# A change to a kernel

A Trainium2 kernel in raw Bass. Each change is traced through the code before it is run; then its result is given, and at the end why.

## The inputs

From the reference program:

~~~python
D_MODEL = 1024
BATCH = 1
SEQ = 512
DEPTH = 1
D_MIX = 2 * D_MODEL
D_POOL = D_MIX // 2
D_MLSTM = D_MIX - D_POOL
POOL_WINDOWS = (2, 4, 8, 16)
N_POOL_GROUPS = len(POOL_WINDOWS)
POOL_GROUP_DIM = D_POOL // N_POOL_GROUPS
N_HEADS = 4
HEAD_DIM = D_MLSTM // N_HEADS
QKV_BLOCK = 4
N_QKV_BLOCKS = D_MLSTM // QKV_BLOCK
CONV_WIDTH = 5
CHUNK = 128
N_DIRS = 2
EPS = 1e-6
NEG_INF = -1e30
DEPTH_2 = 2
N_MIXERS = 2
HEAD_DIM_2 = 64
ROPE_THETA = 10000.0
NORM_EPS = 1e-6
NSA_HEADS = 16
NSA_KV_HEADS = 4
CMP_LEN = 32
CMP_STRIDE = 16
CMP_HIDDEN = 256
SLC_LEN = 64
SLC_TOPK = 16
WIN_LEN = 512
FORCE_BONUS = 1e4
SLC_Q_CHUNK = 16
NSA_IN_DIM = NSA_HEADS * HEAD_DIM_2 + 6 * NSA_KV_HEADS * HEAD_DIM_2 + 3 * NSA_HEADS
SWA_HEADS = 16
SWA_KV_HEADS = 2
SWA_WINDOW = 128
SWA_IN_DIM = SWA_HEADS * HEAD_DIM_2 + 2 * SWA_KV_HEADS * HEAD_DIM_2
Q_BLOCK = 128
D_FF = 2816
CONV_WIDTH_2 = 3
N_A = (DEPTH_2 + 1) // 2
N_B = DEPTH_2 // 2
_drawn_inputs = setup_inputs
def setup_inputs(seed=0):
    out = dict(first_inputs(seed))
    for name, value in second_inputs(seed + 1).items():
        if name != "x":
            out[name + "_2"] = value
    return out
def setup_inputs(seed=0):
    import zlib
    import numpy as np
    out = dict(_drawn_inputs(seed))
    spreads = {}
    factors = {'conv_b': 3.187,
     'nsa_cmp_pe_2': 6.799,
     'nsa_gate_b_2': 3.787,
     'swa_b_qkv_2': 2.982,
     'swa_sinks_2': 59.28,
     'swa_b_o_2': 23.921,
     'ffn_conv_b_2': 3.977,
     'norm_mix_2': 6.056,
     'norm_ffn_2': 2.712,
     'norm_final_2': 7.768}
    for name, (base, spread) in spreads.items():
        noise = np.random.default_rng([zlib.crc32(name.encode()), seed]).standard_normal(out[name].shape)
        drawn = base * np.exp(spread * noise) if base else spread * noise
        out[name] = __import__('jax').numpy.asarray(drawn.astype(out[name].dtype))
    for name, factor in factors.items():
        out[name] = (out[name] * factor).astype(out[name].dtype)
    return out
~~~

## The kernel

This version passes the check below. Parts that the changes do not touch are left out, as marked.

~~~python
from contextlib import ExitStack
import numpy as np
import concourse.bass as bass
from concourse import mybir
F32 = mybir.dt.float32
F32R = mybir.dt.float32r
BF16 = mybir.dt.bfloat16
ALU = mybir.AluOpType
ACT = mybir.ActivationFunctionType
AX = mybir.AxisListType
P = 128
S = 512
NT = S // P
# ... lines 14 to 16 left out
HEADS = 4
HD = 256
# ... lines 19 to 36 left out
W0, T0, _w, _t = {}, {}, 0, 0
# ... lines 38 to 86 left out
NSA_UNITS = [(c, 1 if i >= 2 else 2, m, i) for i in range(NT) for c in range(0, 8, 1 if i >= 2 else 2) for m in range(2)]
# ... lines 88 to 90 left out
def two_tiles(v):
    return sum(1 for c, pairs, m, i in SWA_UNITS[:v + 1] if i >= 1)
# ... lines 93 to 97 left out
        self.eng, self.sem, self.n, self.off = eng, sem, 0, 0
# ... lines 99 to 102 left out
    def wait(self, n=None):
        self.eng.wait_ge(self.sem, self.off + (self.n if n is None else n))
def build(nc, a):
    with ExitStack() as ctx:
        def sb(name, shape, dt=F32):
            return ctx.enter_context(nc.sbuf_tensor("sb_" + name, shape, dt))
        def sem(name):
            return ctx.enter_context(nc.semaphore(name))
# ... lines 111 to 125 left out
        PS = ctx.enter_context(nc.psum_tensor("ps", [P, 8, S], F32))
# ... lines 127 to 144 left out
        H = carve(o_u, NT, 1024)
# ... lines 146 to 150 left out
        V1 = carve(o_v, NT, HEADS, 257)
# ... lines 152 to 157 left out
        PW = [carve(o_b, 1280), carve(o_b + 1280, 1280)]
# ... lines 159 to 180 left out
        CO = carve(o1, KT, S)
# ... lines 182 to 184 left out
        PT_ = carve(o1 + 10240, 2, 2, S)
# ... lines 186 to 200 left out
        SIDE = carve(o2 + 1024, 2, P)
# ... lines 202 to 209 left out
        four = lambda at: small[:, at:at + 16].rearrange("p (v h r) -> p v h r", h=2, r=2)
# ... lines 211 to 233 left out
        freed = sem("freed")
# ... lines 235 to 254 left out
        m_bc, s_mm1, wd_ready, w_exp, p_ready, num_mm, den_ready, fwd_out, bwd_out = (
            sem(x) for x in ("m_bc", "s_mm1", "wd_ready", "w_exp", "p_ready", "num_mm", "den_ready", "fwd_out",
# ... lines 257 to 265 left out
            sem(x) for x in ("xb_ready", "hid_mm", "hid_ready", "cmp_mm", "cmp_ready"))
        cs_mm, cs_arg, cs_exp, cs_norm, cs_t, cs_tout, cs_o, cs_out = (
            sem(x) for x in ("cs_mm", "cs_arg", "cs_exp", "cs_norm", "cs_t", "cs_tout", "cs_o", "cs_out"))
        s_mm, nmax, p_exp, pt_mm, pt_d, pt_a, w_ready, w_copied, o_mm, o_done, merged = (
            sem(x) for x in ("s_mm", "nmax", "p_exp", "pt_mm", "pt_d", "pt_a", "w_ready", "w_copied",
                             "o_mm", "o_done", "merged"))
# ... lines 272 to 278 stand in the diff
        rstd_spread, rstd_copied, sq_pairs = sem("rstd_spread"), sem("rstd_copied"), sem("sq_pairs")
        block = ctx.enter_context(nc.Block())
        def psum(bank, n=S):
            return PS[:, bank, 0:n]
        def xst(name):
            return X0[name]
# ... lines 285 to 313 left out
        def _(pool):
            nc.gpsimd.memset(ones[:], 1.0).then_inc(zero_set, 1)
            nc.gpsimd.memset(eps, EPS).then_inc(zero_set, 1)
            nc.gpsimd.memset(place_w, 0.0).then_inc(zero_set, 1)
            step = Steps(pool, o_step)
            def attention_out(stage, units, v0, swa):
                pool.wait_ge(tile_used, W0[stage])
                if not swa:
# ... lines 322 to 328 stand in the diff
                    pool.wait_ge(o_mm, v - 1)
                    nc.gpsimd.tensor_tensor(PT_[:, v % 2, 1].rearrange("p (s r q) -> p s r q", s=2, q=P),
                                            PTW[v % 2].rearrange("p (r q) -> p r q", q=P).unsqueeze(1).broadcast_to([P, 2, 2, P]),
                                            SIDE.unsqueeze(2).broadcast_to([P, 2, 2, P]), ALU.mult).then_inc(pt_p, 1)
                if swa:
                    sides(0)
                    sides(1)
                for u in range(groups):
                    if swa:
                        sides(u + 2)
                    c, pairs, m, i = units[n * u]
                    t = TO[u % 2][0][:, 0:pairs]
                    at = slice(P * i, P * (i + 1))
                    pool.wait_ge(o_done, v0 + n * u + 1)
                    if not swa:
                        step.mark(nc.gpsimd.tensor_tensor(t, t, CO[:, c:c + pairs, at], ALU.add))
# ... lines 345 to 348 left out
                    for r in range(pairs):
                        step.mark(nc.gpsimd.tensor_copy(XH[:, c + r, at], t[:, r]))
                        step.wait()
                        nc.gpsimd.tensor_tensor(XL[:, c + r, at], t[:, r], XH[:, c + r, at].bitcast(F32), ALU.subtract
# ... lines 353 to 362 left out
            def gated(js):
                for j in js:
# ... lines 365 to 367 left out
            for w in range(1, NW):
                if w == W0["nsa_o"] + 2:
                    attention_out("nsa_o", NSA_UNITS, 0, False)
                if w == W0["swa_o"] + 2:
                    attention_out("swa_o", SWA_UNITS, len(NSA_UNITS), True)
                if w == W0["swa_o"] + 1:
                    continue
# ... lines 375 to 385 left out
                if w == W0["swa"] + 6:
                    pool.wait_ge(freed, T0["swa"] + 2)
                    step.mark(nc.gpsimd.tensor_copy(KS[:, 1], KS[:, 0]))
                    step.wait()
                    nc.gpsimd.memset(KS[:, 1].rearrange("p (t k) -> p t k", k=P)[:, :, 0], 0.0).then_inc(k_cut, 1)
                pool.wait_ge(hi_made, w)
                if w == GATES:
                    nc.gpsimd.tensor_tensor(WH[:, w % SPL, :, DH:DH + 3 * HQ], raw[:, w % RAW, :, 0:3 * HQ],
                                            WH[:, w % SPL, :, 0:3 * HQ].bitcast(F32), ALU.subtract).then_inc(tile_split, 1)
                    continue
# ... lines 396 to 407 left out
        def _(act):
# ... lines 409 to 472 left out
            act.wait_ge(tile_used, W0["wo_pool"])
# ... lines 474 to 476 left out
            for j in range(KT):
                act.wait_ge(xl_ready, X0["wo_pool"] + j + 1)
# ... lines 479 to 505 left out
            def decay(h, j):
                act.wait_ge(wd_ready, 2 * (h + 1))
                for d in range(2):
                    n = 8 * h + 2 * j + d
                    if n >= 8:
                        act.wait_ge(p_ready, n - 7)
# ... lines 512 to 523 left out
            for h in range(HEADS - 1):
# ... lines 525 to 528 left out
                if h == HEADS - 2:
# ... lines 530 to 532 left out
                    for n in range(12):
                        hh = H[:, n % NT, HD * (n // NT):HD * (n // NT + 1)]
                        nc.scalar.activation(hh, hh, ACT.Identity, scale=rv[:, n:n + 1], bias=mb[:, n:n + 1]).then_inc(xhat, 1)
# ... lines 536 to 543 left out
            def gated_high(k):
                if k < KT - 1:
                    act.wait_ge(x_free, x_left("wo_pool", k))
# ... lines 547 to 558 left out
            def two_squares(k):
                act.wait_ge(freed, T0["wo_m"] + k + 1)
# ... lines 561 to 569 left out
            times_gain(lambda k: (freed, T0["wo_m"] + k + 1), "g_mix0", "wo_m", range(KT - 1))
            two_squares(KT - 2)
            times_gain(lambda k: (freed, T0["wo_m"] + KT), "g_mix0", None, [KT - 1])
# ... lines 573 to 583 left out
            def compressed_tokens(tokens):
                for n in tokens:
                    for hh in range(2):
                        half, to = slice(DH * hh, DH * hh + DH), slice(DH * (n % 2), DH * (n % 2) + DH)
                        tok = VC[half].rearrange("p j (c x) -> p j x c", x=CLEN // 2)
                        out = XB[1][to, n // 2].rearrange("p (j h) c -> p h j c", h=2)
                        nc.scalar.activation(out[:, hh, :, 0:CMP], tok[:, :, n % 16, n // 16:n // 16 + CMP], ACT.Identity,
                                             bias=cols[half, COLS["pe_v"] + n:COLS["pe_v"] + n + 1]).then_inc(xv_ready, 1)
            def hidden(kv, n):
                act.wait_ge(hid_mm, n)
                nc.scalar.activation(HID[kv], PS[:, 2 + kv, 0:2 * P].rearrange("p (a b c) -> p a b c", a=2, b=NG),
                                     ACT.Gelu_apprx_tanh).then_inc(hid_ready, 1)
            for j in range(4, 16):
                high(W0["nsa"] + j + 2)
                if j == 4:
                    act.wait_ge(freed, T0["nsa"] + 2)
# ... lines 600 to 608 left out
            def c_tout(i):
                act.wait_ge(cs_t, i + 1)
                if i >= 2:
                    act.wait_ge(cs_o, 2 * (i - 1))
                nc.scalar.copy(PTC[i % 2], psum(6).rearrange("p (g t) -> p g t", g=NG)).then_inc(cs_tout, 1)
            def c_out(i, halves=range(2)):
                for gp in halves:
                    act.wait_ge(cs_o, 2 * i + gp + 1)
                    nc.scalar.copy(CO[:, 4 * gp:4 * gp + 4, P * i:P * (i + 1)], psum(4 + gp).rearrange("p (c t) -> p c t", t=P)
                                   ).then_inc(cs_out, 1)
            def values_out(n):
                act.wait_ge(tok_t, n + 2)
                g = 2 * (n % 2)
                nc.scalar.copy((VS, VW)[n // 2][:, :, g:g + 2, 0:DH], psum(7).rearrange("p (t g d) -> p t g d", t=NT, d=DH)
                               ).then_inc(tok_out, 1)
# ... lines 624 to 631 left out
            values_out(0)
# ... lines 633 to 635 left out
            values_out(1)
            c_tout(1)
            c_out(0)
            c_exp(3)
            values_out(2)
            c_out(1)
            c_tout(2)
            high(W0["nsa_o"] + 1)
            c_out(2)
            c_tout(3)
            def attention(units, v0, swa, last_query=None):
                def exps(v):
                    c, pairs, m, i = units[v - v0]
                    n, row = (P + 1, 2 * P) if swa else (P * (i + 1), P * (i + 1))
                    if v >= 2:
                        act.wait_ge(pt_mm, 2 * (v - 1))
                    for hh in range(2):
                        act.wait_ge(nmax, 2 * v + hh + 1)
                        for r in range(pairs):
                            ins = nc.scalar.activation(PE_[:, v % 2, hh, n * r:n * (r + 1)],
                                                       PS[:, 2 + 2 * (v % 2) + hh, row * r:row * r + n], ACT.Exp,
                                                       bias=nmr[:, v % 4, hh, r:r + 1],
                                                       accum_out=sums[:, v % 4, hh, r:r + 1])
                        ins.then_inc(p_exp, 1)
                def evac(v):
                    c, pairs, m, i = units[v - v0]
                    n = P * pairs * (1 if swa else i + 1)
                    act.wait_ge(pt_mm, 2 * v + 2)
                    if v >= 2:
                        act.wait_ge(o_mm, v - 1)
                    nc.scalar.copy(PTW[v % 2] if swa and i >= 1 else PT_[:, v % 2, 1, 0:n], psum(7, n)).then_inc(pt_a, 1)
                def copy_weight(v):
                    c, pairs, m, i = units[v - v0]
                    act.wait_ge(o_mm, v + 1)
                    if v >= 2:
                        act.wait_ge(o_done, v - 1)
# ... lines 672 to 687 stand in the diff
                        last_query(1)
                copy_weight(last - 1)
            def residual_squares(stage, q):
                done = lambda k: (freed, T0[stage] + k + 1)
                for k in range(KT - 1):
                    high(W0[stage] + k + 2)
# ... lines 694 to 729 left out
            attention(NSA_UNITS, 0, False)
            residual_squares("nsa_o", 3)
            times_gain(lambda k: (freed, T0["nsa_o"] + k + 1), "g_ffn0", "nsa_o")
# ... lines 733 to 745 left out
            def add_bias(j):
                if j in (0, 9):
                    act.wait_ge(freed, T0["swa"] + j + 1)
                    b, bias = TB[:, j // 9], col("b_v") if j == 0 else col("b_q", 7)
                else:
                    act.wait_ge(q_scaled, j)
                    b, bias = psum(BANK[T0["swa"] + j]), col("b_k") if j == 1 else col("b_q", j - 2)
# ... lines 753 to 771 left out
            attention(SWA_UNITS, len(NSA_UNITS), True, last_query)
            residual_squares("swa_o", 5)
            times_gain(lambda k: (freed, T0["swa_o"] + k + 1), "g_ffn1", "swa_o")
# ... lines 775 to 783 left out
            nc.scalar.activation(tok_std, PS[:, 4:8, 0], ACT.Sqrt, scale=1.0 / D, bias=eps).then_inc(std_ready, 1)
# ... lines 785 to 793 left out
        def _(dve):
            step = Steps(dve, dve_step)
            def split_rest(x, gain, order=range(KT), at=0):
                for n, k in enumerate(order):
                    dve.wait_ge(xh_ready, X0[x] + at + n + 1)
# ... lines 799 to 849 left out
            def set_up(j):
                if j == 1:
                    dve.wait_ge(consts_in, 16 * 13)
                if 1 <= j <= 3:
                    nc.vector.tensor_tensor(
                        BD[j - 1], wqkv[:, j - 1].unsqueeze(2).broadcast_to([P, KT, 32, 4]),
                        bdm.unsqueeze(1).unsqueeze(3).broadcast_to([P, KT, 32, 4]), ALU.mult).then_inc(bd_ready, 1)
# ... lines 857 to 942 left out
            nc.vector.tensor_tensor(A[0:64], PS[0:64, 6, :], F[0:64], ALU.subtract).then_inc(a_ready, 1)
# ... lines 944 to 950 left out
            add_residual("wo_pool", tiles=range(2))
            offs = [[0, 512, 896, 1152], [0, 128, 384, 768]]
            def nearest(h):
                for d in range(2):
# ... lines 955 to 957 left out
                    nc.vector.tensor_tensor(WD[:, d], psum(6 + d).rearrange("p (j t) -> p j t", j=NT),
                                            masks[:, d].unsqueeze(1).broadcast_to([P, NT, P]), ALU.add).then_inc(wd_ready, 1)
            def products(h, js):
                if h >= 1:
                    dve.wait_ge(num_mm, 8 * h)
                for j in js:
                    dve.wait_ge(s_mm1, NT * h + j + 1)
                    for d in range(2):
# ... lines 966 to 968 left out
                        nc.vector.scalar_tensor_tensor(PW[d][:, offs[d][j]:offs[d][j] + hi_ - lo_], PS[:, 2 + j, lo_:hi_],
                                                       float(HD) ** -0.5, WE[:, n % 8, 0:hi_ - lo_], ALU.mult, ALU.mult
                                                       ).then_inc(p_ready, 1)
# ... lines 972 to 976 left out
            def head_out(h):
                for i in range(NT):
# ... lines 979 to 981 left out
                    dve.wait_ge(num_mm, 8 * h + 2 * i + 2)
# ... lines 983 to 1009 left out
            add_residual("wo_pool", tiles=range(2, 4))
# ... lines 1011 to 1024 left out
                    add_residual("wo_pool", tiles=[4 + h])
# ... lines 1026 to 1032 left out
            for n in range(12, 16):
                hh = H[:, n % NT, HD * (n // NT):HD * (n // NT + 1)]
                nc.vector.tensor_scalar(hh, hh, mv[:, n, 0:1], rv[:, n:n + 1], ALU.subtract, ALU.mult).then_inc(xhat_last, 1)
            add_residual("wo_pool", tiles=[KT - 2])
# ... lines 1037 to 1049 left out
            add_residual("wo_pool", tiles=[KT - 1])
# ... lines 1051 to 1080 left out
            def compressed_tokens(groups):
                pe0 = COLS["pe_k"]
                for g in groups:
# ... lines 1084 to 1086 left out
                    for par in range(2):
                        for mh in range(2):
                            ins = nc.vector.tensor_tensor(
                                XB[0][DH * par:DH * par + DH, 8 * mh:8 * mh + 8, g, 0:CMP],
                                tok[:, par, :, mh:mh + CMP],
                                pe[:, par, 8 * mh:8 * mh + 8].unsqueeze(2).broadcast_to([DH, 8, CMP]), ALU.add)
                            ins.then_inc(xb_ready, 1)
            t0 = T0["nsa"]
# ... lines 1095 to 1109 left out
            def compressed_keys():
                dve.wait_ge(cmp_mm, 1)
                for odd in range(2):
                    q = slice(DH * odd, DH * odd + DH)
                    nc.vector.tensor_copy(BDK[q, :, CP * odd:CP * odd + CP],
                                          PS[q, 2, 2 * P:3 * P].rearrange("p (g o c) -> p g o c", g=2, o=2)[:, :, odd]
                                          ).then_inc(cmp_ready, 1)
            def compressed_values():
                dve.wait_ge(cmp_mm, 2)
                for r in range(4):
                    q = slice(32 * r, 32 * r + 32)
                    nc.vector.tensor_copy(BDV[q, :, r, :], PS[q, 4, 0:2 * P].rearrange("p (g d) -> p g d", g=2)[:, :, 0:DH]
# ... lines 1122 to 1129 left out
            def c_arg(i):
                s_ = PS[:, 2:4, :].rearrange("p a (r c) -> p a r c", c=P)[:, :, :, 0:2 * CP]
# ... lines 1132 to 1135 left out
                for gp in range(2):
                    step.mark(nc.vector.tensor_reduce(cst[:, 0, 8 * gp:8 * gp + 8],
                                                      s_[:, gp].rearrange("p r (o c) -> p r o c", c=CP), AX.X, ALU.max, negate=True))
# ... lines 1139 to 1141 left out
                for gp in range(2):
                    ins = nc.vector.tensor_tensor(
                        SX[i % 2][:, 8 * gp:8 * gp + 8].rearrange("p (r o) c -> p r o c", o=2),
                        s_[:, gp].rearrange("p r (o c) -> p r o c", c=CP),
                        cst[:, 0, 8 * gp:8 * gp + 8].rearrange("p (r o) -> p r o", o=2).unsqueeze(3).broadcast_to([P, 4, 2, CP]),
                        ALU.add)
                    if gp == 0:
# ... lines 1149 to 1151 left out
            def c_norm(i):
# ... lines 1153 to 1163 left out
                nc.vector.tensor_tensor(SX[i % 2], SX[i % 2], cst[:, 2].unsqueeze(2).broadcast_to([P, HQ, CP]), ALU.mult
# ... lines 1165 to 1168 left out
            nc.vector.tensor_copy(HIDR, HID[1].rearrange("p a (g o) c -> p (a g) (o c)", g=2).unsqueeze(2)
                                  .broadcast_to([P, NG, 2, 2 * CP])).then_inc(kv_ready, 1)
# ... lines 1171 to 1178 left out
            step.mark(nc.vector.tensor_tensor(GT, halves[:, :, 0], rows[:, 0:48].unsqueeze(1).broadcast_to([P, NT, 48]), ALU.add))
# ... lines 1180 to 1183 left out
            c_norm(0)
            tokens(2)
            c_arg(2)
            c_norm(1)
            tokens(3)
            c_arg(3)
# ... lines 1190 to 1199 stand in the diff
                    n = 4 * P if swa else pairs * P * (i + 1)
                    dve.wait_ge(s_mm, v + 1)
                    b = 2 + 2 * (v % 2)
                    s_ = PS[:, b:b + 2, 0:n].rearrange("p h (r n) -> p h r n", r=pairs)
                    low = nmr[:, v % 4, :, 0:pairs]
                    if swa and i >= 1:
                        nc.vector.copy_predicated(s_[:, :, :, 0:P], masks[:, 1].bitcast(mybir.dt.uint16).unsqueeze(1).unsqueeze(1)
                                                  .broadcast_to([P, 2, 2, P]), s_[:, :, :, P:2 * P]).then_inc(picked, 1)
                        dve.wait_ge(picked, two_tiles(v - v0))
                    if swa:
                        s_ = s_[:, :, :, 0:P + 1]
                    for hh in range(2):
                        nc.vector.tensor_reduce(low[:, hh], s_[:, hh], AX.X, ALU.max, negate=True).then_inc(nmax, 1)
                def evac(v):
                    c, pairs, m, i = units[v - v0]
                    n = P * pairs * (1 if swa else i + 1)
# ... lines 1216 to 1228 stand in the diff
                    total, inv = sums[:, v % 4, :, 0:pairs], tot[:, :, 0:pairs]
                    out = WN[:, v % 2, 0:pairs].rearrange("p r (h d) -> p h r d", d=DH)
                    spread = lambda x: x.unsqueeze(3).broadcast_to([P, 2, pairs, DH])
                    if v >= 2:
                        dve.wait_ge(o_mm, v - 1)
                    if swa:
                        step.mark(nc.vector.reciprocal(inv, total))
                        step.wait()
                        nc.vector.tensor_copy(out, spread(inv)).then_inc(w_ready, 1)
                    else:
                        g = GT[:, i].rearrange("p (g r x) -> p g r x", g=NG, x=3)
                        g = g[:, 2 * (c // 4):2 * (c // 4) + 2, c % 4:c % 4 + pairs, 1 + m]
                        step.mark(nc.vector.reciprocal(inv, total))
                        step.wait()
                        nc.vector.tensor_tensor(out, spread(inv), spread(g), ALU.mult).then_inc(w_ready, 1)
                    dve.wait_ge(w_ready, v + 1)
                def output(v):
                    c, pairs, m, i = units[v - v0]
                    dve.wait_ge(o_mm, v + 1)
                    u = (v - v0) // (1 if swa else 2)
                    if u >= 2:
                        dve.wait_ge(merged, chunks[u - 2])
                    dve.wait_ge(w_copied, v + 1)
                    nc.vector.tensor_tensor(TO[u % 2][m][:, 0:pairs], PS[:, v % 2, 0:P * pairs].rearrange("p (r q) -> p r q", q=P),
                                            WB[:, v % 2, 0:pairs], ALU.mult).then_inc(o_done, 1)
                chunks, done = [], NT * KT if swa else 0
                for c, pairs, m, i in units:
                    if m == (0 if swa else 1):
                        done += pairs
# ... lines 1258 to 1270 stand in the diff
                    if v + 1 < last:
                        evac(v + 1)
                        weight(v + 1)
                    if v > v0:
                        output(v - 1)
                    if queries and 1 <= v - v0 <= 4:
                        queries(1 + v - v0)
                output(last - 1)
            def sinks():
# ... lines 1280 to 1282 left out
                step.mark(nc.vector.tensor_scalar(SIDE[:, 1], masks[:, 0], -1.0, 1.0, ALU.mult, ALU.min))
                step.wait()
                step.mark(nc.vector.tensor_scalar(SIDE[:, 0], SIDE[:, 1], -1.0, 1.0, ALU.mult, ALU.add))
# ... lines 1286 to 1300 left out
            def ffn(layer):
                st, t0 = f"gu{layer}", T0[f"gu{layer}"]
# ... lines 1303 to 1335 left out
                        rest(f + 4)
                if layer == 0:
                    sinks()
                for n, k in enumerate(LEFT):
                    if n < KT - 1:
                        dve.wait_ge(down_mm, (KT - 1) * layer + n + 1)
# ... lines 1342 to 1348 stand in the diff
            dve.wait_ge(normed, KT)
            add_residual("nsa_o", tiles=range(KT - 1), behind=lambda k: k and add_square(3, k))
            split_rest("gu0", "g_ffn0", range(5))
            add_residual("nsa_o", tiles=[KT - 1])
            split_rest("gu0", "g_ffn0", range(5, KT), 5)
            add_square(3, KT - 2)
# ... lines 1355 to 1362 left out
            t0 = T0["swa"]
# ... lines 1364 to 1374 left out
            def queries(n):
# ... lines 1376 to 1395 left out
            attention(SWA_UNITS, len(NSA_UNITS), True, queries)
# ... lines 1397 to 1415 left out
        def _(pe):
# ... lines 1417 to 1429 left out
            def channel_major(stage, j, n):
                w, t = W0[stage] + j, T0[stage] + j
# ... lines 1432 to 1547 left out
            def first_two(stage):
                w, t = W0[stage], T0[stage]
# ... lines 1550 to 1574 left out
            def hidden_product(kv):
                pe.wait_ge(*((xv_ready, 64) if kv else (xb_ready, 16)))
                pe.wait_ge(consts_in, 16 * 18)
                for ht in range(2):
                    for m in range(16):
                        ins = mm(PS[:, 2 + kv, P * ht:P * (ht + 1)], CW1[kv][:, m, P * ht:P * (ht + 1)],
                                 XB[kv][:, m].rearrange("p g c -> p (g c)"), start=(m == 0), stop=(m == 15))
                ins.then_inc(hid_mm, 1)
            def compressed_values():
                pe.wait_ge(kv_ready, 1)
                pe.wait_ge(freed, T0["nsa"] + 15)
                for gp in range(2):
                    for ht in range(2):
                        ins = mm(PS[:, 4, P * gp:P * (gp + 1)], HIDR[:, 2 * ht + gp].rearrange("p r c -> p (r c)"),
                                 CW2[:, 1, ht], start=(ht == 0), stop=(ht == 1))
                ins.then_inc(cmp_mm, 1)
            def turn_values(n, src, ready, value, bank_free):
# ... lines 1592 to 1594 left out
                for i in range(NT):
                    ins = nc.tensor.transpose(PS[:, 7, P * i:P * (i + 1)], src[:, P * i:P * (i + 1)], ident[:])
                ins.then_inc(tok_t, 1)
            def head_scores(h, js=range(NT)):
                for j in js:
# ... lines 1600 to 1605 left out
            def merge_maps(n):
# ... lines 1607 to 1609 left out
                for j in range(4 * n, 4 * n + 4):
                    ins = mm(PS[:, 7, P * (j % 4):P * (j % 4) + P], BDT[1][:, j], BDT[0][:, j], start=True, stop=True)
# ... lines 1612 to 1627 left out
            for j in range(KT):
# ... lines 1629 to 1636 left out
                for i in range(NT):
                    ins = mm(PS[:, 5, P * i:P * (i + 1)], U[:, j, UPAD + P * i:UPAD + P * (i + 1)],
                             BD[2][:, j].rearrange("p a b -> p (a b)"), start=True, stop=True)
                ins.then_inc(vt_mm, 1)
                if j % 2 == 1:
                    for q in range(4):
                        n = j - 1 + q // 2
                        ins = mm(PS[32 * q:32 * q + 32, 7, :], wgm[:, 16 * (q % 2) + n], U[:, n, UPAD:UPAD + S] if q % 2 else C[:, n],
# ... lines 1645 to 1653 left out
            for j in range(2):
                channel_major("wo_pool", j, KT)
            offs = [[0, 512, 896, 1152], [0, 128, 384, 768]]
            def maxima_rows(h):
                if h == 0:
                    pe.wait_ge(nm_ready, 1)
                    pe.wait_ge(g16, 1)
                    pe.wait_ge(a_ready, 1)
                else:
                    pe.wait_ge(w_exp, 8 * h)
                    pe.wait_ge(wd_ready, 2 * h)
                for d in range(2):
# ... lines 1666 to 1688 stand in the diff
                    pe.wait_ge(wd_ready, 2 * HEADS)
                elif j < 6:
                    pe.wait_ge(fwd_out, NT * (HEADS - 1) + 2 + j // 2)
                    pe.wait_ge(bwd_out, NT * (HEADS - 1) + 2 + j // 2)
                else:
                    pe.wait_ge(yc_ready, j - 5)
                pe.wait_ge(*((xhat_last, 4) if j >= 6 else (xhat, 4 * (j // 2) + 4)))
                for i in range(NT):
                    ins = nc.tensor.transpose(PS[:, TURNED[j], P * i:P * (i + 1)], H[:, i, P * j:P * (j + 1)], ident[:])
# ... lines 1698 to 1700 left out
            pe.wait_ge(freed, T0["wo_pool"] + 2)
            for n, src in ((0, gr[3]), (1, gr[5])):
                for i in range(NT):
                    ins = nc.tensor.transpose(PS[:, 1, 64 * (4 * n + i):64 * (4 * n + i) + 64], src[0:64, P * i:P * (i + 1)],
                                              ident[0:64, 0:64])
            ins.then_inc(cols_mm, 1)
            channel_major("wo_pool", 2, KT)
            pe.wait_ge(acol_ready, 1)
            channel_major("wo_pool", 3, KT)
            for h in range(HEADS - 1):
# ... lines 1711 to 1713 left out
                if h < HEADS - 2:
                    pe.wait_ge(fwd_out, NT * (h + 1))
                    pe.wait_ge(bwd_out, NT * (h + 1))
                    channel_major("wo_pool", 4 + h, KT)
            numerators(HEADS - 1)
            turn_head(0)
            turn_head(1)
            pe.wait_ge(fwd_out, NT * (HEADS - 1) + 2)
            pe.wait_ge(bwd_out, NT * (HEADS - 1) + 2)
            channel_major("wo_pool", KT - 2, KT)
            for j in range(2, 6):
                turn_head(j)
            channel_major("wo_pool", KT - 1, KT)
# ... lines 1727 to 1734 left out
            for ht in range(2):
                ins = mm(PS[:, 2, 2 * P:3 * P], CW2[:, 0, ht], HID[0][:, ht].rearrange("p g c -> p (g c)"), start=(ht == 0), stop=(ht == 1))
# ... lines 1737 to 1739 left out
            def c_scores(i):
                if i == 0:
                    pe.wait_ge(freed, T0["nsa"] + 16)
# ... lines 1743 to 1745 left out
                for gp in range(2):
                    mm(psum(2 + gp).rearrange("p (r c) -> p r c", c=P), identb[:],
                       cmask[:, i].unsqueeze(1).broadcast_to([P, 4, P]), start=True, stop=False)
                    for r in range(4):
                        ins = mm(PS[:, 2 + gp, P * r:P * (r + 1)], QN[:, 4 * gp + r, P * i:P * (i + 1)], BDK[:, gp],
                                 start=False, stop=(r == 3))
                ins.then_inc(cs_mm, 1)
            def c_turn(i):
# ... lines 1754 to 1756 left out
                for n in range(4):
                    ins = nc.tensor.transpose(PS[:, 6, P * n:P * (n + 1)],
                                              SX[i % 2][:, 4 * n:4 * n + 4].rearrange("p r c -> p (r c)"), ident[:])
                ins.then_inc(cs_t, 1)
            def c_out(i):
                pe.wait_ge(cs_tout, i + 1)
                pe.wait_ge(cmp_ready, 6)
                for c in range(KT):
                    gp, r = c // 4, c % 4
                    if i >= 1 and r == 0:
                        pe.wait_ge(cs_out, 2 * (i - 1) + gp + 1)
                    ins = mm(PS[:, 4 + gp, P * r:P * (r + 1)], BDV[:, gp, 2 * (c % 2):2 * (c % 2) + 2].rearrange("p r d -> p (r d)"),
                             PTC[i % 2][:, c // 2], start=True, stop=True)
                    if r == 3:
                        ins.then_inc(cs_o, 1)
            def last_tile_part(ks):
                w, t = W0["nsa"] + 20, T0["nsa"] + 20
# ... lines 1774 to 1782 left out
            t0 = T0["nsa"]
# ... lines 1784 to 1794 left out
            c_out(0)
# ... lines 1796 to 1799 left out
            c_out(1)
            c_turn(2)
            last_tile_part(range(4, KT))
            c_out(2)
            c_turn(3)
            def last_chunk():
                turn_values(4, TS, freed, t0 + 21, 4)
                c_out(3)
                pe.wait_ge(tok_out, 4)
                pe.wait_ge(freed, T0["nsa_o"])
            def attention(stage, units, v0, swa, lead=None, last_tile=None):
                def score(v):
                    c, pairs, m, i = units[v - v0]
                    js = key_tiles(i, swa)
# ... lines 1814 to 1817 left out
                    if swa:
                        pe.wait_ge(*((q_last, 1) if c == 6 else (freed, T0["swa"] + 2 + c + pairs)))
                        pe.wait_ge(sink_ready, 1)
                        pe.wait_ge(k_cut, 1)
                    if swa and v == v0 + 1:
                        pe.wait_ge(freed, T0["swa"] + 7)
                    s_ = [PS[:, 2 + 2 * (v % 2) + hh, 0:n * pairs].rearrange("p (r n) -> p r n", r=pairs) for hh in range(2)]
                    at = KEYS2 + P * i
                    for r in range(pairs):
                        for hh in range(2):
                            half = slice(DH * hh, DH * hh + DH)
                            q = QN[half, c + r, P * i:P * (i + 1)]
                            if swa and i >= 1:
                                keys = arena[half, at:at + 6 * P].rearrange("p (b k) -> p b k", k=3 * P)[:, :, 0:P]
                                mm(s_[hh][:, r].rearrange("p (b k) -> p b k", k=P), q, keys, start=(r == 0), stop=False)
                            else:
                                mm(s_[hh][:, r, 0:P * (i + 1)], q, K[half, 0:P * (i + 1)], start=(r == 0), stop=False)
                    for hh in range(2):
                        if swa:
                            ins = mm(s_[hh][:, :, P], oneb[:, 0:1].broadcast_to([P, P]), sink_rows[:, 8 * hh + c:8 * hh + c + pairs],
                                     start=False, stop=(i >= 1))
                        if not swa or i == 0:
                            ins = mm(s_[hh][:, :, P * i:P * (i + 1)], identb[:], masks[:, 1].unsqueeze(1).broadcast_to([P, pairs, P]),
                                     start=False, stop=True)
                    ins.then_inc(s_mm, 1)
                def turn(v):
                    c, pairs, m, i = units[v - v0]
                    for hh in range(2):
                        pe.wait_ge(p_exp, 2 * v + hh + 1)
                        if v >= 1:
                            pe.wait_ge(pt_a if hh else pt_d, v)
                        tiles = 1 if swa else i + 1
                        for b in range(pairs * tiles):
                            at = (P + 1) * b if swa else P * b
                            ins = nc.tensor.transpose(PS[:, 6 + hh, P * b:P * (b + 1)], PE_[:, v % 2, hh, at:at + P], ident[:])
                        ins.then_inc(pt_mm, 1)
# ... lines 1854 to 1860 stand in the diff
                    for r in range(pairs):
                        nc.tensor.transpose(PS[:, v % 2, P * (2 + r):P * (3 + r)], WN[:, v % 2, r], ident[:])
                    js = range(i, max(i - 2, -1), -1) if swa else range(i + 1)
                    for n, j in enumerate(js):
                        V = VW if m else VS
                        for hh in range(2):
                            g = hh if swa else 2 * (c // 4) + hh
                            pt = PT_[:, v % 2, hh, 0:P * pairs * len(js)]
                            pt = pt.rearrange("p (j r q) -> p j r q", r=pairs, q=P) if swa else pt.rearrange("p (r j q) -> p j r q", r=pairs, q=P)
                            ins = mm(PS[DH * hh:DH * hh + DH, v % 2, 0:P * pairs].rearrange("p (r q) -> p r q", q=P), V[:, j, g],
                                     pt[:, n], start=(n == 0), stop=(n == len(js) - 1))
                    ins.then_inc(o_mm, 1)
                last = v0 + len(units)
                score(v0)
                if lead:
                    lead()
                    turn(v0)
                    pe.wait_ge(cs_out, 2 * NT)
                score(v0 + 1)
                if last_tile:
                    last_tile()
                    pe.wait_ge(freed, T0["swa"] + 8)
                    pe.wait_ge(tok_out, 5)
                    turn(v0)
                for v in range(v0, last):
                    if v + 2 < last:
                        score(v + 2)
# ... lines 1888 to 1898 stand in the diff
                merged_part(stage, 0, range(most, KT))
                merged_part(stage, 1, range(3, KT))
            def ffn(layer, q):
                st, sd = f"gu{layer}", f"down{layer}"
                w0, t0, x0 = W0[st], T0[st], X0[st]
                wd, xd = W0[sd], X0[sd]
                linear(st, 2 * FT, q)
                order = sorted(range(KT), key=lambda k: last_in_bank(k, st, 2 * FT))
                for f in range(FT):
# ... lines 1908 to 1910 left out
                    if f == 0:
# ... lines 1912 to 1920 left out
                        continue
# ... lines 1922 to 1930 left out
            attention("nsa_o", NSA_UNITS, 0, False, last_chunk)
            pe.wait_ge(o_done, len(NSA_UNITS))
# ... lines 1933 to 1938 left out
            attention("swa_o", SWA_UNITS, len(NSA_UNITS), True, None, lambda: channel_major("swa", 9, 10))
            pe.wait_ge(o_done, len(NSA_UNITS) + len(SWA_UNITS))
# ... lines 1941 to 1943 left out
            for n, squares in enumerate((SQ6[0], SQ6[2], RMS)):
                pe.wait_ge(*((sq_pairs, n + 1) if n < 2 else (sq_acc, 7 * 6 + 3)))
                for i in range(NT):
                    ins = mm(PS[:, 4 + i, 0:1], squares[:, P * i:P * (i + 1)], ones[:, 0:1], start=(n == 0), stop=(n == 2))
# ... lines 1948 to 1950 left out
            for bank in (2, 3):
                for i in range(NT):
                    ins = nc.tensor.transpose(PS[:, bank, P * i:P * (i + 1)], tok_rstd[:, i:i + 1].broadcast_to([P, P]), ident[:])
# ... lines 1954 to 1961 left out
def _constants():
# ... lines 1963 to 1984 left out
    return {
        "ident": np.eye(P, dtype=np.float32),
        "masks": masks, "cmask": cmask,
        "invc": np.ascontiguousarray(np.broadcast_to(invc, (P, 4, S))),
# ... lines 1989 to 1991 left out
def _layout(i):
# ... lines 1993 to 1995 left out
    head_nsa = [(2 * (c // 4) + hh) * 4 + c % 4 for c in range(8) for hh in range(2)]
    head_swa = [hh * 8 + c for c in range(8) for hh in range(2)]
# ... lines 1998 to 2007 left out
    swa = np.concatenate([sw[:, HQ * DH:HQ * DH + P][:, k2], sw[:, :HQ * DH][:, rot(head_swa)], sw[:, HQ * DH + P:]], 1)
# ... lines 2009 to 2060 left out
~~~

## The check

Each version is built for the chip and then run in the instruction-level simulator with its race detector on. The run must end, and the outputs must be finite and agree with the reference within bounds. A version can fail by a data race, a semaphore race, a deadlock, NaN or inf, wrong values, a read of memory that it has not written, or a refusal by the build. The simulator fills memory that was never written with NaN and refuses most reads of bytes that still belong to an earlier tile.

## Change 1, to the kernel above

~~~diff
--- before.py
+++ after.py
@@ -272,7 +272,7 @@
         o_step = sem("o_step")
         qb_ready, q_scaled = sem("qb_ready"), sem("q_scaled")
         sink_ready = sem("sink_ready")
-        k_cut, picked, pt_p = sem("k_cut"), sem("picked"), sem("pt_p")
+        k_cut, picked, pt_p, pt_last = sem("k_cut"), sem("picked"), sem("pt_p"), sem("pt_last")
         q_last = sem("q_last")
         ff_conv, ff_silu, mid_ready, down_mm = sem("ff_conv"), sem("ff_silu"), sem("mid_ready"), sem("down_mm")
         out_done = sem("out_done")
@@ -322,7 +322,7 @@
                     pool.wait_ge(cs_out, 2 * NT)
                 n, groups = (1 if swa else 2), len(units) // (1 if swa else 2)
                 def sides(u):
-                    if u >= len(units) or units[u][3] == 0:
+                    if u >= len(units) - 1 or units[u][3] == 0:
                         return
                     v = v0 + u
                     pool.wait_ge(pt_a, v + 1)
@@ -672,16 +672,20 @@
                     nc.scalar.copy(WB[:, v % 2, 0:pairs], PS[:, v % 2, 2 * P:2 * P + P * pairs].rearrange("p (r q) -> p r q", q=P)
                                    ).then_inc(w_copied, 1)
                 last = v0 + len(units)
+                if not swa:
+                    values_out(3)
                 exps(v0)
                 if not swa:
-                    values_out(3)
-                    c_out(3, [1])
+                    evac(v0)
                 for v in range(v0, last):
+                    if swa and v < last - 1:
+                        evac(v)
                     if v + 1 < last:
                         exps(v + 1)
                     if last_query and v == v0:
                         last_query(0)
-                    evac(v)
+                    if not swa and v > v0:
+                        evac(v)
                     if v > v0:
                         copy_weight(v - 1)
                     if last_query and v == v0 + 1:
@@ -1190,10 +1194,11 @@
             c_norm(2)
             c_norm(3)
             tokens(4)
-            def last_chunk(n):
-                if n == 0:
-                    dve.wait_ge(cs_o, 2 * NT - 1)
-                    nc.vector.tensor_copy(CO[:, 0:4, P * (NT - 1):S], psum(4).rearrange("p (c t) -> p c t", t=P)).then_inc(cs_out, 1)
+            def last_chunk():
+                for gp in range(2):
+                    dve.wait_ge(cs_o, 2 * NT - 1 + gp)
+                    nc.vector.tensor_copy(CO[:, 4 * gp:4 * gp + 4, P * (NT - 1):S], psum(4 + gp).rearrange("p (c t) -> p c t", t=P)
+                                          ).then_inc(cs_out, 1)
             def attention(units, v0, swa, queries=None):
                 def maxima(v):
                     c, pairs, m, i = units[v - v0]
@@ -1216,13 +1221,17 @@
                     dve.wait_ge(pt_mm, 2 * v + 1)
                     if v >= 2:
                         dve.wait_ge(o_mm, v - 1)
-                    if swa and i >= 1:
-                        ins = nc.vector.tensor_tensor(PT_[:, v % 2, 0].rearrange("p (s r q) -> p s r q", s=2, q=P),
-                                                      psum(6, n).rearrange("p (r q) -> p r q", q=P).unsqueeze(1).broadcast_to([P, 2, 2, P]),
-                                                      SIDE.unsqueeze(2).broadcast_to([P, 2, 2, P]), ALU.mult)
-                    else:
-                        ins = nc.vector.tensor_copy(PT_[:, v % 2, 0, 0:n], psum(6, n))
-                    ins.then_inc(pt_d, 1)
+                    if not swa or i == 0:
+                        nc.vector.tensor_copy(PT_[:, v % 2, 0, 0:n], psum(6, n)).then_inc(pt_d, 1)
+                        return
+                    sides(v, 0).then_inc(pt_d, 1)
+                    if v == v0 + len(units) - 1:
+                        dve.wait_ge(pt_mm, 2 * v + 2)
+                        sides(v, 1).then_inc(pt_last, 1)
+                def sides(v, hh):
+                    return nc.vector.tensor_tensor(PT_[:, v % 2, hh].rearrange("p (s r q) -> p s r q", s=2, q=P),
+                                                   psum(6 + hh, 2 * P).rearrange("p (r q) -> p r q", q=P).unsqueeze(1).broadcast_to([P, 2, 2, P]),
+                                                   SIDE.unsqueeze(2).broadcast_to([P, 2, 2, P]), ALU.mult)
                 def weight(v):
                     c, pairs, m, i = units[v - v0]
                     dve.wait_ge(p_exp, 2 * v + 2)
@@ -1258,13 +1267,17 @@
                         chunks.append(done)
                 last = v0 + len(units)
                 maxima(v0)
-                if queries:
+                if swa:
                     queries(0)
-                maxima(v0 + 1)
-                if queries:
+                    maxima(v0 + 1)
                     queries(1)
-                evac(v0)
-                weight(v0)
+                    evac(v0)
+                    weight(v0)
+                else:
+                    last_chunk()
+                    evac(v0)
+                    weight(v0)
+                    maxima(v0 + 1)
                 for v in range(v0, last):
                     if v + 2 < last:
                         maxima(v + 2)
@@ -1342,7 +1355,7 @@
                     else:
                         dve.wait_ge(tile_used, W0[f"down{layer}"] + FT)
                     nc.vector.tensor_tensor(R[:, k], psum(k), R[:, k], ALU.add).then_inc(down_added, 1)
-            attention(NSA_UNITS, 0, False, last_chunk)
+            attention(NSA_UNITS, 0, False)
             dve.wait_ge(merged, NT * KT)
             for k in range(KT):
                 norm_tile(k, "g_out", RS1)
@@ -1666,23 +1679,34 @@
                     q = slice(32 * d, 32 * d + 32)
                     mm(psum(6 + d), ident[q, 32 * d + h:32 * d + h + 1].broadcast_to([32, P]), NM[q], start=True, stop=True
                        ).then_inc(m_bc, 1)
+            def numerator(h, i, d):
+                js = range(i + 1) if d == 0 else range(i, NT)
+                for j in js:
+                    at = offs[d][j] + (P * (i - j) if d == 0 else P * i)
+                    ins = mm(PS[:, 2 * (i % 3) + d, 0:257], PW[d][:, at:at + P], V1[:, j, h], start=(j == js[0]), stop=(j == js[-1]))
+                return ins
             def numerators(h):
-                pe.wait_ge(p_ready, 8 * (h + 1))
+                early = 2 if h == HEADS - 1 else 0
                 if h >= 1:
                     pe.wait_ge(fwd_out, NT * h)
                     pe.wait_ge(bwd_out, NT * h)
+                if early:
+                    pe.wait_ge(freed, T0["wo_pool"] + 6)
+                    pe.wait_ge(p_ready, 8 * h + 4)
+                    for i in range(early):
+                        numerator(h, i, 0)
+                pe.wait_ge(p_ready, 8 * (h + 1))
                 for i in range(NT):
                     if i == NT - 1:
                         pe.wait_ge(fwd_out, NT * h + 1)
                         pe.wait_ge(bwd_out, NT * h + 1)
+                    if i < early:
+                        numerator(h, i, 1).then_inc(num_mm, 2)
+                        continue
                     for d in range(2):
                         if i == 0:
                             pe.wait_ge(freed, T0["wo_pool"] + (3 + d if h == 0 else min(4 + h, 6)))
-                        js = range(i + 1) if d == 0 else range(i, NT)
-                        for j in js:
-                            at = offs[d][j] + (P * (i - j) if d == 0 else P * i)
-                            ins = mm(PS[:, 2 * (i % 3) + d, 0:257], PW[d][:, at:at + P], V1[:, j, h], start=(j == js[0]), stop=(j == js[-1]))
-                        ins.then_inc(num_mm, 1)
+                        numerator(h, i, d).then_inc(num_mm, 1)
             def turn_head(j):
                 if j < 2:
                     pe.wait_ge(w_exp, 8 * HEADS)
@@ -1854,7 +1878,10 @@
                 def output(v):
                     c, pairs, m, i = units[v - v0]
                     pe.wait_ge(pt_d, v + 1)
-                    pe.wait_ge(*((pt_p, two_tiles(v - v0)) if swa and i >= 1 else (pt_a, v + 1)))
+                    if swa and v == last - 1:
+                        pe.wait_ge(pt_last, 1)
+                    else:
+                        pe.wait_ge(*((pt_p, two_tiles(v - v0)) if swa and i >= 1 else (pt_a, v + 1)))
                     if v >= 2:
                         pe.wait_ge(o_done, v - 1)
                     pe.wait_ge(w_ready, v + 1)
@@ -1888,11 +1915,14 @@
                     if v + 2 == last and not swa:
                         pe.wait_ge(p_exp, 2 * (last - 1))
                         merged_part(stage, 0, range(MERGED_PARTS[stage][0]))
+                    if v == v0 and not swa:
+                        output(v)
                     if v + 1 < last:
                         turn(v + 1)
                     if last_tile and v < v0 + 2:
                         pe.wait_ge(freed, T0["swa"] + 9 + v - v0)
-                    output(v)
+                    if v > v0 or swa:
+                        output(v)
                 early, most = MERGED_PARTS[stage]
                 merged_part(stage, 0, range(early, most))
                 merged_part(stage, 1, range(3))
~~~

### Trace

1. The hunks in order.
   - Semaphores: `pt_last` is added.
   - Pool `sides`: skips the last unit (`u >= len(units) - 1`), so one `pt_a` wait and one `pt_p` increment go.
   - ACT `attention`: NSA runs `values_out(3)`, `exps(v0)`, `evac(v0)`; `c_out(3, [1])` goes. SWA runs `evac(v)` before `exps(v + 1)` and skips the last.
   - DVE `last_chunk`: copies banks 4 and 5 into `CO`, two `cs_out` increments.
   - DVE `evac`: calls a new `sides(v, hh)`. The last unit also does bank 7, with `pt_last`.
   - DVE prologue: NSA order becomes maxima(v0), last_chunk, evac, weight, maxima(v0+1). The call loses its argument.
   - PE `numerators`: head 3 starts units i=0,1 of d=0 after `p_ready` 28; `num_mm` gets +2.
   - PE `output`: the last SWA unit waits `pt_last`.
   - PE loop: NSA `output(v0)` goes before `turn(v0 + 1)`.

2. NSA prologue, with v0 = 0. PE: score(0) gives `s_mm` 1; the lead does turn_values(4), c_out(3), waits `tok_out` 4; then turn(0), `cs_out` 8, score(1). ACT: values_out(3) waits `tok_t` 5, which turn_values(4) raises, and nothing printed there needs `exps(0)`. So `tok_out` 4 arrives. DVE maxima(0) gives `nmax` 2, ACT exps(0) gives `p_exp` 2, and PE turn(0) gives `pt_mm` 2. ACT evac(0) then gives `pt_a` 1. The body of turn_values is left out, but the ACT work that now precedes it in time is only what preceded `exps(0)` before. No cycle is visible.

3. DVE in the same stretch: last_chunk waits `cs_o` 7 then 8, both from PE c_out(3), which follows score(0) and turn_values(4). Evac(0) waits `pt_mm` 1, weight(0) `p_exp` 2, maxima(1) `s_mm` 2. Score(1) waits `cs_out` 8, made of ACT's six from c_out(0..2) and DVE's two. It closes without a loop, and banks 4 and 5 are read before score(1) rewrites them.

4. Can DVE's `cs_out` increment meet PE's wait for 6, meant for ACT? In c_out(3), gp 1 waits `cs_out` 2*2+1+1 = 6 after `cs_o` 7 may have released DVE. But c_out(3) starts with `pe.wait_ge(cs_tout, i + 1)`, that is 4, and ACT issues c_out(2) before c_tout(3). The Trainium skill's PSUM page says the ScalarE queue is strict FIFO; that alone speaks of the queue rather than completion. Both are PSUM reads on one engine with increments attached, and the first `cs_out` increment by DVE still waits on `cs_o` 7 after `cs_tout` 4, so the six ACT increments precede it. The new second DVE increment waits on `cs_o` 8, after PE's wait for 6, so the change adds no new meeting. `CO[:, 4:8, 384:512]` has one writer, and Pool waits `cs_out` 8.

5. NSA loop, v=0. PE: score(2), output(0), turn(1). Output(0) needs `pt_d` 1 (DVE evac 0), `pt_a` 1 (ACT evac 0, before exps(1)), `w_ready` 1 (weight(0), before maxima(1)). All come before anything that needs turn(1). Then exps(1) needs `nmax` 4 from maxima(1), and turn(1) needs `p_exp` 4, `pt_d` 1, `pt_a` 1. DVE maxima(2) needs `s_mm` 3 from score(2), issued before output(0).
   Bank 0 for output(0): the lead's `pe.wait_ge(freed, T0["nsa_o"])` precedes it. VS is complete through `tok_out` 4.
   v=1: ACT exps(2) needs `pt_mm` 2; evac(1) needs 4; copy_weight(0) needs `o_mm` 1. DVE evac(2) needs `pt_mm` 5, `o_mm` 1; output(0) needs `w_copied` 1.
   Last: v=47, ACT evac(47), copy_weight(46), then copy_weight(47). Each evac runs exactly once, as v0 is skipped in the loop.

6. Does an earlier evac(0) trample a tenant of `PT_`? `PT_` spans o1+10240 to o1+12288 and `CO` spans o1 to o1+4096, so the two are disjoint. Work on PE up to c_out(3) precedes turn(0), and the skill's TensorE page states that matmuls start and end in program order, so `pt_mm` covers its reads. The other carves there are left out.

7. SWA ACT, v0 = 48 (8+8+16+16 units). evac(48) waits `pt_mm` 98. PE: score(48), score(49), channel_major(9), `freed` T0+8, `tok_out` 5, turn(48). None of it needs exps(49). Does it need last_query(0), now behind evac(48)? That body is left out. The printed add_bias(9) waits `freed` T0+10, so if it is what last_query calls, it lies after T0+8. No printed line closes a cycle.
   Middle v: evac(v) needs `pt_mm` 2v+2; turn(v) sits in PE trip v-1 and needs exps(v), `pt_a` v. evac(v-1) precedes exps(v) on ACT, so the chain runs forward. It also needs `o_mm` v-1, from output(v-2) in trip v-2, before turn(v).

8. Last SWA unit, L = last-1. ACT skips evac(L), so `pt_a` ends at L. Waiters: turn(L) needs `pt_a` L, met by evac(L-1); output(L) now waits `pt_last`; Pool sides(L) returns first. DVE evac(L) does hh 0, then `pt_mm` 2L+2, then hh 1. That turn needs exps(L) and `pt_a` L, neither behind DVE evac(L).
   If the last unit had i == 0, `return` would skip `pt_last` and hang output(L). The SWA_UNITS line is left out; i = 3 is the likely value.
   Hazards: `PT_[:, L % 2, 1]` was read by output(L-2), covered by `o_mm` L-1, which also follows Pool's write through `pt_p`. Bank 7 was read by ACT evac(L-1) before `pt_a` L let turn(L) write.

9. DVE `sides` operands: 512 elements of `PT_` as (2, 2, 128); bank 6 or 7, 256 elements as (2, 128), broadcast; SIDE as before. One PSUM input, SBUF output, legal for VectorE. SIDE is written on DVE in sinks() and has been read this way already.

10. Numerators, h = 3. `p_ready` 28 = 24+4 means j=0,1 for both d if js ascends, as `dve.wait_ge(s_mm1, NT * h + j + 1)` fits. numerator(0,0) reads PW[0] at 0; numerator(1,0) reads 128 and 512. DVE meanwhile writes j=2,3 at 896 and 1152: disjoint.
    Banks: (0,0) is bank 0, (1,0) is bank 2. Scores for j sit in 2+j, so bank 2 was last read by j=0, done by `p_ready` 26; DVE still reads banks 4 and 5. The old head's outputs are drained by `fwd_out` and `bwd_out` 12, and `freed` +6 equals the old min(7, 6).
    Accumulation groups open and close whole in their own bank.

11. `num_mm` for head 3: 24, then 26 after (0,1), 28 after (1,1), then singles to 32. head_out waits 26 for i=0 and 28 for i=1, so totals match. The d=0 matmuls complete earlier on the same queue. Is +2 legal? The overview in the Trainium skill says compute semaphores step by 1, while the Bass rule says they can. `then_inc` takes a count; nothing printed shows a refusal, though it is a build risk. `i == 3` waits `fwd_out` 13, reachable after `num_mm` 26.

12. Weighing: every printed count balances. The riskiest new access is DVE's write of `PT_[:, L % 2, 1]` from bank 7, closed by `dve.wait_ge(pt_mm, 2 * v + 2)`, `o_mm` and `pt_last`. Residual doubts are the +2 increment, the unseen last_query and the order of SWA_UNITS. The forecast is a pass.

Verdict before the run: it passes the check (chance of passing: 80 in 100).

### Result

The version passed the check.

## Why change 1 passed

A near version failed with a semaphore race:

~~~text
SemaphoreRace: PE (I-13429) waits for semaphore $222 pt_p >= 11, which can be met by Pool (I-1238) (incremented it to 11) and also by DVE (I-6478) (incremented it to 12): on hardware the wait may pass after either.
~~~

From that version to this one:

~~~diff
--- before.py
+++ after.py
@@ -273,5 +273,5 @@
         qb_ready, q_scaled = sem("qb_ready"), sem("q_scaled")
         sink_ready = sem("sink_ready")
-        k_cut, picked, pt_p = sem("k_cut"), sem("picked"), sem("pt_p")
+        k_cut, picked, pt_p, pt_last = sem("k_cut"), sem("picked"), sem("pt_p"), sem("pt_last")
         q_last = sem("q_last")
         ff_conv, ff_silu, mid_ready, down_mm = sem("ff_conv"), sem("ff_silu"), sem("mid_ready"), sem("down_mm")
@@ -1228,5 +1228,5 @@
                     if v == v0 + len(units) - 1:
                         dve.wait_ge(pt_mm, 2 * v + 2)
-                        sides(v, 1).then_inc(pt_p, 1)
+                        sides(v, 1).then_inc(pt_last, 1)
                 def sides(v, hh):
                     return nc.vector.tensor_tensor(PT_[:, v % 2, hh].rearrange("p (s r q) -> p s r q", s=2, q=P),
@@ -1879,5 +1879,8 @@
                     c, pairs, m, i = units[v - v0]
                     pe.wait_ge(pt_d, v + 1)
-                    pe.wait_ge(*((pt_p, two_tiles(v - v0)) if swa and i >= 1 else (pt_a, v + 1)))
+                    if swa and v == last - 1:
+                        pe.wait_ge(pt_last, 1)
+                    else:
+                        pe.wait_ge(*((pt_p, two_tiles(v - v0)) if swa and i >= 1 else (pt_a, v + 1)))
                     if v >= 2:
                         pe.wait_ge(o_done, v - 1)
~~~

The delicate place is the handover of the last SWA unit's second half from Pool to DVE. With L that unit, PE issues `turn(v + 1)` before `output(v)`, so turn(L) comes before output(L-1). Once turn(L) has run, DVE's evac(L) may finish `sides(v, 1)` before Pool has finished unit L-1; its other waits, `pt_mm` 2L+2 and `o_mm` L-1, do not involve that Pool write.

In the near version DVE ended with `.then_inc(pt_p, 1)`, on the semaphore that Pool raises for the earlier units. The message shows it: PE waits for `pt_p >= 11`, met by Pool (to 11) or by DVE (to 12). Ten Pool increments plus DVE's could also make 11, and output(L-1) would read half 1 of `PT_` before Pool wrote it.

Here DVE raises `pt_last`, and only output(L) waits on it with `pe.wait_ge(pt_last, 1)`. So `pt_p` has one incrementing engine, Pool, and 11 means Pool's eleventh write.

The rule comes from the message: a wait must not be satisfiable by different, unordered increments. The ordering facts come from the code. That the near version would read stale data on a chip is likely, not run.

The trace in hindsight. The forecast was right. Step 8 carried it: "output(L) now waits `pt_last`", with `pt_mm` 2L+2 and `o_mm` L-1 guarding the write. It balanced the counts but never asked why Pool and DVE need separate semaphores; step 4 put that question only to `cs_out`. Step 8 guessed i = 3 from a left-out list; the message's DVE increment of `pt_p` to 12 shows that the last unit has i >= 1, so `return` does not skip `pt_last`. Step 7 rested on the unseen body of last_query, and step 2 on the three lines left out of turn_values, whose other lines are printed; the pass settles both for deadlock. Step 11's doubt over `then_inc(num_mm, 2)` is settled for the build and simulator, not for the chip.

To carry over. When one unit's work moves to another engine, check whether its increment lands on a semaphore the old engine still raises for earlier units; if the new increment is ordered neither after a wait for an earlier count nor after the increments which that wait counts, the wait can be met by the wrong one, and a separate semaphore removes that.
